# A change to a kernel

A Trainium2 kernel in Tile. Each change is traced through the code before it is run; then its result is given, and at the end why.

## The inputs

From the reference program:

~~~python
D_MODEL = 1024
BATCH = 1
SEQ = 512
DEPTH = 2
GRID_W = 64
CTX_LEN = 256
N_Q_HEADS = 8
N_KV_HEADS = 2
HEAD_DIM = 64
ATTN_WIDTH = N_Q_HEADS * HEAD_DIM
KV_WIDTH = N_KV_HEADS * HEAD_DIM
Q_BLOCK = 128
ROPE_THETA = 10000.0
POOL_WINDOWS = (2, 4, 8, 16)
N_POOL_GROUPS = 4
POOL_GROUP_DIM = 128
POOL_WIDTH = N_POOL_GROUPS * POOL_GROUP_DIM
MIX_IN_WIDTH = ATTN_WIDTH + 2 * KV_WIDTH + POOL_WIDTH
MIX_OUT_WIDTH = ATTN_WIDTH + POOL_WIDTH
CONV_WIDTH = D_MODEL
CONV_K = 3
N_EXPERTS = 16
EXPERT_FF = 1024
CAPACITY_FACTOR = 2
NORM_EPS = 1e-6
DEEPNORM_ALPHA = (2 * DEPTH) ** 0.25
DEEPNORM_BETA = (8 * DEPTH) ** -0.25
kernel_name = 'hybrid_flow_trunk_gqa_pool_shortconv_ecmoe'
_drawn_inputs = setup_inputs
def setup_inputs(seed: int = 0) -> dict:
    key = jax.random.key(seed)
    ks = jax.random.split(key, 24)
    f32 = jnp.float32
    n_even = (DEPTH + 1) // 2
    n_odd = DEPTH // 2
    def dense(k, shape, fan_in, mult=1.0):
        return jax.random.normal(k, shape, f32) * (mult * fan_in ** -0.5)
    def gain(k, shape):
        return 1.0 + 0.02 * jax.random.normal(k, shape, f32)
    def small(k, shape):
        return 0.02 * jax.random.normal(k, shape, f32)
    return {
        'x': jax.random.normal(ks[0], (BATCH, SEQ, D_MODEL), f32),
        'c': jax.random.normal(ks[1], (BATCH, D_MODEL), f32),
        'ctx': jax.random.normal(ks[2], (BATCH, CTX_LEN, D_MODEL), f32),
        'c_ctx': jax.random.normal(ks[3], (D_MODEL,), f32),
        'w_mod': dense(ks[4], (DEPTH, D_MODEL, 6 * D_MODEL), D_MODEL, 0.5),
        'b_mod': 0.01 * jax.random.normal(ks[5], (DEPTH, 6 * D_MODEL), f32),
        'ln_mix_g': gain(ks[6], (DEPTH, D_MODEL)),
        'ln_mix_b': small(ks[7], (DEPTH, D_MODEL)),
        'ln_ffn_g': gain(ks[8], (DEPTH, D_MODEL)),
        'ln_ffn_b': small(ks[9], (DEPTH, D_MODEL)),
        'w_mix_in': dense(ks[10], (n_even, D_MODEL, MIX_IN_WIDTH), D_MODEL),
        'q_norm_g': gain(ks[11], (n_even, HEAD_DIM)),
        'k_norm_g': gain(ks[12], (n_even, HEAD_DIM)),
        'w_pool_grp': dense(ks[13], (n_even, N_POOL_GROUPS, POOL_GROUP_DIM, POOL_GROUP_DIM), POOL_GROUP_DIM),
        'pool_scale': gain(ks[14], (n_even, POOL_WIDTH)),
        'w_mix_out': dense(ks[15], (n_even, MIX_OUT_WIDTH, D_MODEL), MIX_OUT_WIDTH, DEEPNORM_BETA),
        'w_conv_in': dense(ks[16], (n_odd, D_MODEL, 3 * CONV_WIDTH), D_MODEL),
        'conv_w': dense(ks[17], (n_odd, CONV_K, CONV_WIDTH), CONV_K),
        'w_conv_out': dense(ks[18], (n_odd, CONV_WIDTH, D_MODEL), CONV_WIDTH, DEEPNORM_BETA),
        'w_router': dense(ks[19], (DEPTH, D_MODEL, N_EXPERTS), D_MODEL),
        'w_exp_gate': dense(ks[20], (DEPTH, N_EXPERTS, D_MODEL, EXPERT_FF), D_MODEL),
        'w_exp_up': dense(ks[21], (DEPTH, N_EXPERTS, D_MODEL, EXPERT_FF), D_MODEL),
        'w_exp_down': dense(ks[22], (DEPTH, N_EXPERTS, EXPERT_FF, D_MODEL), EXPERT_FF, DEEPNORM_BETA),
    }
def setup_inputs(seed=0):
    import zlib
    import numpy as np
    out = dict(_drawn_inputs(seed))
    spreads = {}
    factors = {'ctx': 8.0,
     'c_ctx': 7.531,
     'b_mod': 8.0,
     'q_norm_g': 8.0,
     'k_norm_g': 8.0,
     'pool_scale': 8.0}
    for name, (base, spread) in spreads.items():
        noise = np.random.default_rng([zlib.crc32(name.encode()), seed]).standard_normal(out[name].shape)
        drawn = base * np.exp(spread * noise) if base else spread * noise
        out[name] = __import__('jax').numpy.asarray(drawn.astype(out[name].dtype))
    for name, factor in factors.items():
        out[name] = (out[name] * factor).astype(out[name].dtype)
    return out
~~~

## The kernel

This version passes the check below. Parts that the changes do not touch are left out, as marked.

~~~python
from contextlib import ExitStack
import numpy as np
import concourse.bass as bass
import concourse.tile as tile
from concourse import mybir
F32 = mybir.dt.float32
F32R = mybir.dt.float32r
BF16 = mybir.dt.bfloat16
AF = mybir.ActivationFunctionType
ALU = mybir.AluOpType
AX = mybir.AxisListType
PSUM = bass.MemoryType.PSUM
P = 128
D = 1024
KO = D // P
S = 512
TT = S // P
C = 256
NH = 8
NKV = 2
HD = 64
KH = KO // 2
KEYS = S + C
KT = KEYS // P
NE = 16
CAP = 64
EPS = 1e-6
ALPHA = (2 * 2) ** 0.25
WIN = (2, 4, 8, 16)
NEG = -1.0
PAD = 8
PW = S + 2 * PAD
_C = {}
# ... lines 34 to 40 stand in the diff
NCONST = _const_layout()
def _const_array():
    a = np.zeros((P, NCONST), np.float32)
    def put(name, v):
        o, n = _C[name]
        a[:, o:o + n] = np.asarray(v, np.float32).reshape(P, n)
    put("ident", np.eye(P))
    put("tri", np.triu(np.ones((P, P))))
    t = np.arange(S)
    row = (t // 64).astype(np.float32)
    col = (t % 64).astype(np.float32)
    inv = (np.float32(10000.0) ** (-np.arange(0, 32, 2, dtype=np.float32) / np.float32(32))).astype(np.float32)
    ang = np.concatenate([row[:, None] * inv, col[:, None] * inv], -1).astype(np.float32)
    cos, sin = np.cos(ang).astype(np.float32), np.sin(ang).astype(np.float32)
    put("cos", np.concatenate([cos, cos], -1).reshape(TT, P, HD).transpose(1, 0, 2))
# ... lines 56 to 65 stand in the diff
    iv = np.ones((4, 16))
    for g, w in enumerate(WIN):
        for i in range(w // 2):
            iv[g, i] = 1.0 / (i + w // 2)
        for i in range(w // 2 - 1):
            iv[g, 8 + i] = 1.0 / (w - 1 - i)
    put("inv", np.broadcast_to(iv, (P, 4, 16)))
    return a
_V = {}
# ... lines 75 to 81 stand in the diff
NVEC = _vec_layout()
def _cols(v):
    v = np.asarray(v)
    return np.moveaxis(v.reshape(v.shape[:-1] + (KO, P)), -1, 0)
def _pk(w):
# ... lines 87 to 89 left out
def _side(w):
    return np.stack([_pk(v) for v in np.split(np.asarray(w), 2, 1)])
def _half(w):
    return np.ascontiguousarray(_pk(w).reshape(P, 2, KO // 2, -1).transpose(1, 0, 2, 3))
def _pack(inp):
    g = {k: np.asarray(v) for k, v in inp.items()}
    o = {}
    o["cst"] = _const_array()
    vec = np.empty((P, NVEC), np.float32)
    def put(name, v):
        a, n = _V[name]
        vec[:, a:a + n] = v.reshape(P, n)
    put("cond", np.stack([_cols(g["c"][0]), _cols(g["c_ctx"])], -1))
    put("bcol", _cols(g["b_mod"].reshape(2, 6, D)))
    put("lng", _cols(np.stack([g["ln_mix_g"][0], g["ln_ffn_g"][0], g["ln_mix_g"][1]])))
    put("lnb", _cols(np.stack([g["ln_mix_b"][0], g["ln_ffn_b"][0], g["ln_mix_b"][1]])))
# ... lines 106 to 111 stand in the diff
    o["x"] = np.ascontiguousarray(g["x"][0].reshape(TT, P, D).transpose(1, 0, 2))
    w = g["w_mod"].reshape(2, KO, P, 6, 4, 256)
    ss = np.stack([w[:, :, :, [0, 1]], w[:, :, :, [3, 4]]], 1)
    ss = ss.transpose(0, 1, 5, 3, 2, 4, 6).reshape(2, 2, 4, P, KO, 512)
    gt = g["w_mod"].reshape(2, KO, P, 6, 2, 512)[:, :, :, [2, 5]].transpose(0, 3, 4, 2, 1, 5)
    o["wmod"] = np.concatenate([ss[:, 0], gt[:, 0], ss[:, 1], gt[:, 1]], 1)
    o["bmod"] = np.ascontiguousarray(g["b_mod"])
    perm = np.concatenate([np.arange(0, HD, 2), np.arange(1, HD, 2)])
    w = g["w_mix_in"][0]
    qk = (np.arange(NH + NKV)[:, None] * HD + perm[None]).reshape(-1)
    o["wqkv"] = _half(np.concatenate([w[:, qk], w[:, 640:768]], 1))
# ... lines 123 to 126 left out
    ci = g["w_conv_in"][0].reshape(KO, P, 3, KO, P)
# ... lines 128 to 133 left out
class Trunk:
    def __init__(self, nc, tc, ins, out, ctx):
        self.nc, self.tc, self.ins, self.out, self.ctx = nc, tc, ins, out, ctx
# ... lines 137 to 143 left out
    def cv(self, name, rows=P):
        o, n = _C[name]
        return self.cst[:rows, o:o + n]
    def vv(self, name):
        o, n = _V[name]
        return self.vec[:, o:o + n]
    def block(self, b, dt=F32, n=4096):
        self.n += 1
        return self.base.tile([P, n], dt, tag=f"B{b}" if isinstance(b, int) else b, name=f"blk{b}_{self.n}")
    def load(self, b, src, n):
        t = self.block(b)
        self.nc.sync.dma_start(t[:, :n], src)
        return t
    def next_load(self, b):
        it = self.queue.pop(0) if self.queue else None
        if it:
            name, src, n = it
            self.w[name] = (self.load(b, src, n), b)
        else:
            self.freed.append(b)
    def rows(self):
        return self.base.tile([P, 512], F32, name="rows", tag="rows")
    def split(self, hi, lo, src, eng=None):
        nc = self.nc
        nc.scalar.copy(hi, src)
        (eng or nc.vector).tensor_tensor(lo, src, hi.bitcast(F32), ALU.subtract)
    def mm3(self, out, ah, al, bh, bl, start, stop):
        mm = self.nc.tensor.matmul
        mm(out, ah, bh, start=start, stop=False)
        mm(out, ah, bl, start=False, stop=False)
        mm(out, al, bh, start=False, stop=stop)
    def rsqrt(self, r, v, pool):
        nc = self.nc
        n = list(v.shape)
        t = pool.tile(n, F32, name="rs_t", tag="rs_t", bufs=2)
        nc.scalar.activation(t, v, AF.Ln)
        nc.scalar.activation(r, t, AF.Exp, scale=-0.5)
        self.newton(r, v, t)
    def newton(self, r, v, t):
        nc = self.nc
        if v.shape[1] == 1:
            nc.vector.scalar_tensor_tensor(t, r, v, r, ALU.mult, ALU.mult)
        else:
            nc.vector.tensor_tensor(t, r, r, ALU.mult)
            nc.vector.tensor_tensor(t, t, v, ALU.mult)
        nc.vector.tensor_scalar(t, t, -0.5, 1.5, ALU.mult, ALU.add)
        nc.vector.tensor_tensor(r, r, t, ALU.mult)
# ... lines 191 to 195 left out
    def ln_finish(self, lt, n_out, y, pool, on_act=False):
        nc = self.nc
        st, mv, s = lt
# ... lines 199 to 206 left out
    def ln_rows(self, layer, ffn, pool, scale=True):
# ... lines 208 to 216 left out
    def residual(self, tt, gb):
# ... lines 218 to 220 left out
        nc.gpsimd.tensor_tensor(a, a, gb[1], ALU.add)
    def bank(self, tag="sc", shape=(P, 512), name="p"):
        return self.ps.tile(list(shape), F32, tag=tag, name=f"{name}_{tag}", bufs=4 if tag == "sc" else 1)
    def mod_a(self, W, R, rows):
        nc = self.nc
        W = W.rearrange("p (k n) -> p k n", k=KO)
        for k in range(KO):
            c = 32 * (k % 4)
            nc.tensor.matmul(R[c:c + 32, :], self.condp[:, k, :], W[:, k], start=k < 4, stop=k >= 4)
        nc.scalar.copy(rows, R)
# ... lines 231 to 237 stand in the diff
        for s in range(dst.shape[1]):
            nc.vector.tensor_tensor(dst[:, s, :, 2 * j:2 * j + 2], p4[:, s], bias, ALU.add)
    def mod_item(self, layer, i, misc):
        nc = self.nc
        name = f"m{layer}_{i}"
        st = {}
        def first():
            W, b = self.w[name]
            st["rows"] = self.rows()
            self.mod_a(W, misc("mod_R"), st["rows"])
            self.next_load(b)
        def second():
            rows = st["rows"]
            g, j = divmod(i, 6)
            if j < 4:
                m = self.mlat[:, g]
                self.mod_cols(layer, g, j, rows, misc("mod_pc"), m[:, None])
                if j == 3:
                    self.fold(self.FG if g else self.NG, m, 2 * layer if g else 1)
                return
            hf = j - 4
            p_b = misc("mod_b")
            if g == 0:
                nc.tensor.matmul(p_b, self.cv("selb"), rows, start=True, stop=True)
                sl = self.m2b[:, hf * 512:(hf + 1) * 512]
                nc.vector.tensor_tensor(sl, p_b, sl, ALU.add)
            else:
                r = slice(64 * hf, 64 * hf + 64)
                nc.tensor.matmul(p_b[r, :], self.cv("selb")[:, 0:64], rows, start=True, stop=True)
                nc.vector.tensor_tensor(self.m5b[r, :], p_b[r, :], self.m5b[r, :], ALU.add)
        return first, second
# ... lines 269 to 276 left out
    def fold(self, GB, m, ln):
        nc = self.nc
        g = self.vv("lng")[:, ln * KO:(ln + 1) * KO]
        b = self.vv("lnb")[:, ln * KO:(ln + 1) * KO]
        nc.vector.tensor_scalar(m[:, 1], m[:, 1], 1.0, None, ALU.add)
        nc.vector.tensor_tensor(GB[:, 0], g, m[:, 1], ALU.mult)
        nc.vector.tensor_tensor(GB[:, 1], b, m[:, 1], ALU.mult)
        nc.vector.tensor_tensor(GB[:, 1], GB[:, 1], m[:, 0], ALU.add)
    def run(self):
        nc, tc, ctx, ins = self.nc, self.tc, self.ctx, self.ins
        self.base = base = ctx.enter_context(tc.tile_pool(name="base", bufs=1))
# ... lines 288 to 294 stand in the diff
        self.FG = base.tile([P, 2, KO], F32, name="FG")
        self.NG = base.tile([P, 2, KO], F32, name="NG")
        self.m5b = base.tile([P, 512], F32, name="m5b")
        self.slotT = base.tile([P, TT, NE], F32, name="slotT")
        self.gateT = base.tile([P, TT, NE], F32, name="gateT")
        self.smc = base.tile([P, 4], F32, name="smc")
        self.slotb = base.tile([NE, S], BF16, name="slotb")
        nc.gpsimd.memset(self.condp, 0.0)
        nc.scalar.activation(self.condp[:, :, 0:2], self.vv("cond").rearrange("p (k s) -> p k s", s=2), AF.Silu)
        nc.scalar.preload_act_table_set("natural_log_exp_and_others")
        def item(name, ap):
            pat = {3: "p a b -> p (a b)", 4: "p a b c -> p (a b c)"}[len(ap.shape)]
            return name, ap.rearrange(pat), int(np.prod(ap.shape[1:]))
        def experts(l):
            return [item(f"{n}{l}_{e}_{h}", ins["w" + n][l, e, h])
                    for e in range(NE) for n in ("g", "u", "d") for h in range(2)]
        ci = [item(f"ci{f}", ins["wci"][f]) for f in range(KO)]
        m = [[item(f"m{l}_{i}", ins["wmod"][l, i]) for i in range(12)] for l in range(2)]
# ... lines 313 to 319 stand in the diff
        self.moe(0)
        self.layer1_mixer()
        self.moe(1)
    def layer0_mixer(self):
        nc, tc, ins, base = self.nc, self.tc, self.ins, self.base
# ... lines 325 to 378 stand in the diff
                    return rows
                def mod0_cols(p, rows):
                    self.mod_cols(0, 0, p, rows, misc("mod_pc"), mc)
# ... lines 382 to 388 stand in the diff
                                                ALU.mult, ALU.add)
                        self.split(hi, lo, xx[:, k])
                def mm_q(k):
                    for t in range(TT):
                        sl = slice(t * P, (t + 1) * P)
                        self.mm3(psq[t], uH[:, k, sl], uL[:, k, sl], wr[:, k % 2, 0, 0:512], wr[:, k % 2, 1, 0:512],
                                 k == 0, k == KO - 1)
                def mm_kv(k):
                    for t in (4, 5, 0, 1, 2, 3):
                        hi, lo = (uH[:, k], uL[:, k]) if t < TT else (uc[:, k, 0], uc[:, k, 1])
                        sl = slice((t % TT) * P, (t % TT + 1) * P)
                        self.mm3(pskv[t // 2][:, t % 2], hi[:, sl], lo[:, sl], wr[:, k % 2, 0, 512:768],
# ... lines 401 to 407 stand in the diff
                    mm_q(2 * p)
                    mm_kv(2 * p)
                    prep(2 * p + 1)
                    if p < 3:
# ... lines 412 to 590 stand in the diff
                while size < w:
                    nxt = bufs[0]
                    bufs.reverse()
                    lo = 2 * size - 1
                    nc.gpsimd.tensor_tensor(nxt[:, lo:PW], cur[:, lo:PW], cur[:, lo - size:PW - size], ALU.add)
                    cur = nxt
                    size *= 2
                src = cur[:, PAD + w // 2 - 1:PAD + w // 2 - 1 + S]
                pin = pp[:, g, PAD:PAD + S]
                nc.vector.scalar_tensor_tensor(pd, src, 1.0 / w, pin, ALU.mult, ALU.subtract)
# ... lines 601 to 605 left out
            def pool_mm(g):
                pg = misc("p_g")
# ... lines 608 to 611 left out
            def norm(i, osb):
# ... lines 613 to 616 left out
                def fin():
                    p_r = misc("p_r")
# ... lines 619 to 622 left out
                    self.split(apH[:, i], apL[:, i], osb)
                return fin
            def pv(i, kt, p_o, pts):
                kv = i // 2
# ... lines 627 to 658 stand in the diff
                        nc.scalar.activation(pt, p_t, AF.Exp)
# ... lines 660 to 686 stand in the diff
        Y = H if layer == 0 else self.A
        wr = self.vv("wr").rearrange("p (l k e) -> p l k e", l=2, k=KO)[:, layer]
        misc = lambda name: self.bank(name=name)
        p_ls = [self.bank(q, (P, NE), "p_l") for q in "gu"]
        p_a = self.bank("d", (NE, S), "p_a")
        steps = [s for l, i in mods for s in self.mod_item(l, i, misc)]
        tail = [s for l, i in tail for s in self.mod_item(l, i, misc)]
        tmp = [sp[:, i * 512:i * 512 + 512] for i in range(2)]
        us = [sp[:, (2 + i) * 512:(3 + i) * 512].rearrange("p (k n) -> p k n", k=KH) for i in range(3)]
        work = sp[:NE, 5 * 512:6 * 512]
# ... lines 697 to 701 left out
        st = wk.tile([P, TT, 4, 6], F32, name="o_st")
        mvs = wk.tile([P, TT, 2], F32, name="o_mv")
        rr = wk.tile([P, TT, 3], F32, name="o_r")
# ... lines 705 to 708 left out
        def consts():
            pc = misc("p_cc")[:, 0:2 * NE].rearrange("p (a e) -> p a e", a=2)
# ... lines 711 to 716 left out
        def project(t, n0, n1):
            sl = slice(t * P, (t + 1) * P)
            p_y = self.bank(name="p_y")[:, 0:n1 - n0]
            o = 512 * (n0 // 512)
            for k in range(KO):
                wh, wl = (v[:, n0 - o:n1 - o] for v in w[n0 // 512][k])
# ... lines 723 to 829 left out
    def topk(self, layer, aff, work, steps):
        nc, tc = self.nc, self.tc
        ident = self.cv("ident")
        with tc.tile_pool(name=f"tk{layer}", bufs=1) as wk:
# ... lines 834 to 863 left out
    def moe(self, layer):
        nc, tc, ins = self.nc, self.tc, self.ins
        last = layer == 1
        H = self.H
        if layer == 0:
            self.A = self.base.tile([P, TT, D], F32, tag="A", name="A")
        A = self.A
        with tc.tile_pool(name=f"ex{layer}", bufs=2) as wk:
# ... lines 872 to 913 left out
                st = wk.tile([P, S], F32R, name="st")
                nc.vector.tensor_scalar(st, pb, self.cv("slot1"), None, ALU.is_equal)
# ... lines 916 to 1030 left out
        sl = slice(b * 256, b * 256 + 256)
        u = wk.tile([P, 2, 256], F32, name="u1t", tag="sel")
        pt = self.bank(shape=(P, 2, 256), name="p_tr")
# ... lines 1034 to 1053 left out
        raw = self.w[f"ci{f}"][0][:, :3072].rearrange("p (b k c) -> p b k c", b=3, k=KO)[:, (1, 2, 0)[b]]
# ... lines 1055 to 1058 left out
        nc, tc, ins, base = self.nc, self.tc, self.ins, self.base
        uH, uL = self.u1
        with tc.tile_pool(name="l1", bufs=1) as pool:
# ... lines 1062 to 1064 left out
            hx = base.tile([P, TT, D], F32, tag="H", name="H")
# ... lines 1066 to 1134 left out
    ins = {k: nc.dram_tensor(k, v.shape, mybir.dt.from_np(v.dtype), kind="ExternalInput").ap()
           for k, v in arrays.items()}
# ... lines 1137 to 1143 left out
~~~

## The check

Each version is built for the chip and then run in the instruction-level simulator with its race detector on. The run must end, and the outputs must be finite and agree with the reference within bounds. A version can fail by a data race, a semaphore race, a deadlock, NaN or inf, wrong values, a read of memory that it has not written, or a refusal by the build. The simulator fills memory that was never written with NaN and refuses most reads of bytes that still belong to an earlier tile. Tile gives a tile its slot at its first write; tiles of one tag take their slots in the order in which the code first writes them, while other ready work may be reordered; a deadlock over slots is found when the kernel is built. The race detector takes semaphore waits and drains, with what follows from them, as order. Queue order serves between TensorE's matmuls and transposes, except in the row-tile case below; on another engine it does not order a compute instruction's write after an earlier compute instruction's read, whatever the distance. It also counts as data races, when nothing orders them, two engines on one PSUM bank and 32-partition quadrant, reads included; two matmuls from different row tiles of one tiling mode into one bank and quadrant; and two Pool instructions in which different Q7 cores both read or both write the same 16 partitions, the cores being counted from each operand's start partition. A wait on an engine's compute instruction covers its earlier compute instructions. Most reads of SBUF or PSUM bytes last written under another tensor's name are refused, padding included.

## Change 1, to the kernel above

~~~diff
--- before.py
+++ after.py
@@ -34,7 +34,7 @@
 def _const_layout():
     off = 0
     for name, n in (("ident", P), ("tri", P), ("cos", TT * HD), ("sin", TT * HD), ("iota", CAP),
-                    ("slot1", 1), ("sel2", 2), ("selb", P), ("inv", 4 * 16)):
+                    ("slot1", 1), ("selb", P), ("inv", 4 * 16)):
         _C[name] = (off, n)
         off += n
     return off
@@ -56,10 +56,6 @@
     put("sin", np.concatenate([-sin, sin], -1).reshape(TT, P, HD).transpose(1, 0, 2))
     put("iota", np.broadcast_to(np.arange(1, CAP + 1), (P, CAP)))
     put("slot1", (np.arange(P) % CAP) + 1)
-    s2 = np.zeros((P, 2))
-    s2[0::32, 0] = 1
-    s2[1::32, 1] = 1
-    put("sel2", s2)
     sb = np.zeros((P, P))
     sb[0::32] = 1
     put("selb", sb)
@@ -75,7 +71,7 @@
 def _vec_layout():
     off = 0
     for name, n in (("cond", KO * 2), ("bcol", 2 * 6 * KO), ("lng", 3 * KO), ("lnb", 3 * KO),
-                    ("pscale", 4), ("convw", 3 * KO), ("wr", 2 * KO * NE)):
+                    ("pscale", 4), ("convw", 3 * KO), ("wr", 2 * KO * NE), ("sel2", 2)):
         _V[name] = (off, n)
         off += n
     return off
@@ -106,6 +102,10 @@
     put("pscale", g["pool_scale"][0].reshape(4, P).T)
     put("convw", np.moveaxis(_cols(g["conv_w"][0]), 1, 2))
     put("wr", np.stack([_pk(g["w_router"][l]) for l in range(2)], 1))
+    s2 = np.zeros((P, 2), np.float32)
+    s2[0::32, 0] = 1
+    s2[1::32, 1] = 1
+    put("sel2", s2)
     o["vec"] = vec
     o["xl"] = _pk(g["x"][0].T)
     o["xctx"] = _pk(g["ctx"][0].T)
@@ -231,7 +231,7 @@
     def mod_cols(self, layer, g, j, rows, pc, dst):
         nc = self.nc
         for b in range(4):
-            nc.tensor.matmul(pc[:, 2 * b:2 * b + 2], rows[:, b * P:(b + 1) * P], self.cv("sel2"),
+            nc.tensor.matmul(pc[:, 2 * b:2 * b + 2], rows[:, b * P:(b + 1) * P], self.vv("sel2"),
                              start=True, stop=True)
         bias = self.vv("bcol").rearrange("p (l i k) -> p l i k", l=2, i=6)[:, layer, 3 * g:3 * g + 2, 2 * j:2 * j + 2]
         p4 = pc[:, 0:8].rearrange("p (t k s) -> p s t k", t=2, k=2)
@@ -288,7 +288,6 @@
         self.cst = base.tile([P, NCONST], F32, name="cst")
         self.vec = base.tile([P, NVEC], F32, name="vec")
         nc.sync.dma_start(self.vec, ins["vec"])
-        nc.sync.dma_start(self.cst, ins["cst"])
         self.condp = base.tile([P, KO, 32], F32, name="condp")
         self.identb = base.tile([NE, NE], BF16, name="identb")
         self.mlat = base.tile([P, 2, 2, KO], F32, name="mlat")
@@ -313,7 +312,7 @@
         wco = [item(f"wco{h}", ins["wco"][h]) for h in range(2)]
         self.item, self.mitems = item, m
         self.w, self.freed = {}, []
-        self.queue = (m[0][4:] + m[1][:1] + [None] + m[1][1:4] + experts(0) + ci[:4] + [None] * 4
+        self.queue = (m[0][4:] + [None] * 2 + m[1][:4] + experts(0) + ci[:4] + [None] * 4
                       + m[1][4:6] + [ci[4]] + m[1][6:8] + ci[5:7] + m[1][8:10] + [ci[7]] + wco + m[1][10:]
                       + experts(1))
         self.layer0_mixer()
@@ -325,54 +324,68 @@
         ident = self.cv("ident")
         with ExitStack() as st:
             pool = st.enter_context(tc.tile_pool(name="l0", bufs=1))
+            ps = st.enter_context(tc.tile_pool(name="l0ps", bufs=1, space=PSUM))
+            bk = lambda tag, name, n=512, bufs=1: ps.tile([P, n], F32, tag=tag, name=name, bufs=bufs)
+            misc = lambda name: bk("misc", name)
             wgrp = pool.tile([P, 4, P], F32, name="wgrp")
             identr = pool.tile([P, P], F32R, name="identr")
             ones = pool.tile([P, 1], F32, name="ones")
+            zero = pool.tile([P, 1], F32, name="zero")
             mc = pool.tile([P, 2, 2, KO], F32, name="mc")
             kH = pool.tile([P, NKV, KEYS], F32R, name="kH")
             kL = pool.tile([66, NKV, KEYS], F32R, name="kL")
             v = pool.tile([P, KT, NKV * HD], F32, name="v")
+            ms = [pool.tile([P, TT, P], F32R, name=f"ms{i}") for i in range(2)]
+            junk = pool.tile([P, KEYS], BF16, name="junk")
+            nmx = pool.tile([P, NH, TT], F32, name="nmx")
+            sm = pool.tile([P, NH, TT], F32, name="sm")
+            ri = pool.tile([P, NH, TT], F32, name="ri")
             with ExitStack() as s2:
                 qp = s2.enter_context(tc.tile_pool(name="l0q", bufs=1))
                 gq = qp.tile([P, 2 * HD], F32, name="gq")
+                khl = qp.tile([P, 2 * KT, P], F32R, name="khl")
+                ssk, rk, tk = (qp.tile([P, 2 * KT], F32, name=f"k_{i}") for i in range(3))
+                ssq, rq, tq = (qp.tile([P, TT, NH], F32, name=f"q_{i}") for i in range(3))
                 nc.gpsimd.dma_start(gq, ins["qkg"].broadcast_to([P, 2 * HD]))
                 nc.gpsimd.dma_start(wgrp, ins["wgrp"])
                 nc.gpsimd.memset(ones, 1.0)
+                nc.gpsimd.memset(zero, 0.0)
                 mi = self.mitems[0]
                 ld = lambda b, it: self.load(b, it[1], it[2])
-                xl = ld(4, self.item("", ins["xl"]))
-                xk = ld(5, self.item("", ins["xctx"]))
-                ps = s2.enter_context(tc.tile_pool(name="l0ps", bufs=1, space=PSUM))
-                psq = [ps.tile([P, 512], F32, name=f"psq{t}") for t in range(TT)]
-                pskv = [ps.tile([P, 2, 256], F32, name=f"pskv{t}") for t in range(3)]
-                misc = lambda name: ps.tile([P, 512], F32, tag="misc", name=name)
-                wq = [None, None]
+                xl, xk = self.block(4), self.block(5)
+                wq = [self.block(1), None]
+                xl3 = xl.rearrange("p (k n) -> p k n", k=KO)
+                xk3 = xk[:, :KO * C].rearrange("p (k n) -> p k n", k=KO)
+                wq3 = lambda h: wq[h][:, :KH * 768].rearrange("p (k n) -> p k n", k=KH)
+                def load_pair(p):
+                    k = slice(2 * p, 2 * p + 2)
+                    if p == 2:
+                        wq[1] = self.block(2)
+                    kk = slice(2 * p % KH, 2 * p % KH + 2)
+                    nc.sync.dma_start(xl3[:, k], ins["xl"][:, k])
+                    nc.sync.dma_start(wq3(p // 2)[:, kk], ins["wqkv"][p // 2][:, kk])
+                    nc.sync.dma_start(xk3[:, k], ins["xctx"][:, k])
                 wm = [None] * 4
                 wm[0] = ld(0, mi[0])
-                wq[0] = ld(1, self.item("", ins["wqkv"][0]))
+                load_pair(0)
+                nc.sync.dma_start(self.cst, ins["cst"])
                 wm[1] = ld(3, mi[1])
-                tab = qp.tile([P, 2, 2, TT, HD], F32, name="tab")
+                load_pair(1)
+                psq2 = [bk("S", f"psq{i}", 1024, 2) for i in range(2)]
+                psq = [psq2[t // 2][:, (t % 2) * 512:(t % 2) * 512 + 512] for t in range(TT)]
+                pskv = [bk("T", "pskv0", bufs=2), bk("T", "pskv1", bufs=2), bk("o", "pskv2")]
+                pskv = [q.rearrange("p (t n) -> p t n", t=2) for q in pskv]
                 nc.vector.tensor_copy(self.identb, self.cv("ident", NE)[:, 0:NE])
                 nc.vector.tensor_copy(identr, ident)
                 for kv in range(NKV):
                     nc.vector.tensor_copy(kL[64:66, kv, :], ones[64:66, :].to_broadcast([2, KEYS]))
-                cs = self.cv("cos").rearrange("p (t i) -> p t i", t=TT)
-                sn = self.cv("sin").rearrange("p (t i) -> p t i", t=TT)
-                nc.vector.tensor_scalar(gq[:, 0:HD], gq[:, 0:HD], HD ** -0.5, None, ALU.mult)
-                for a in range(2):
-                    ga = gq[:, a * HD:(a + 1) * HD]
-                    nc.vector.tensor_tensor(tab[:, a, 0], cs, ga[:, None, :].to_broadcast([P, TT, HD]), ALU.mult)
-                    for e in range(2):
-                        o = slice(32 * e, 32 * e + 32)
-                        x = slice(32 - 32 * e, 64 - 32 * e)
-                        nc.vector.tensor_tensor(tab[:, a, 1, :, o], sn[:, :, o],
-                                                ga[:, None, x].to_broadcast([P, TT, 32]), ALU.mult)
+                for m in ms:
+                    nc.gpsimd.tensor_copy(m.rearrange("p t c -> p (t c)"), zero.to_broadcast([P, TT * P]))
+                nc.gpsimd.tensor_scalar(gq[:, 0:HD], gq[:, 0:HD], HD ** -0.5, None, ALU.mult)
                 uH = self.block(6, F32R).rearrange("p (k n) -> p k n", k=KO)
                 uL = self.block(7, F32R).rearrange("p (k n) -> p k n", k=KO)
                 uc = base.tile([P, KO, 2, C], F32R, tag="A", name="uc")
                 wr = base.tile([P, 2, 2, 768], F32R, tag="H", name="wring")
-                xl3 = xl.rearrange("p (k n) -> p k n", k=KO)
-                xk3 = xk[:, :KO * C].rearrange("p (k n) -> p k n", k=KO)
                 def mod0(p):
                     rows = self.rows()
                     self.mod_a(wm[p], misc("mod_R"), rows)
@@ -382,7 +395,7 @@
                     sc = mc[:, :, 1, 2 * p:2 * p + 2]
                     nc.vector.tensor_scalar(sc, sc, 1.0, None, ALU.add)
                 def prep(k):
-                    w = wq[k // KH][:, :KH * 768].rearrange("p (k n) -> p k n", k=KH)[:, k % KH]
+                    w = wq3(k // KH)[:, k % KH]
                     self.split(wr[:, k % 2, 0], wr[:, k % 2, 1], w)
                     for s, (xx, hi, lo) in enumerate(((xl3, uH[:, k], uL[:, k]), (xk3, uc[:, k, 0], uc[:, k, 1]))):
                         nc.vector.tensor_scalar(xx[:, k], xx[:, k], mc[:, s, 1, k:k + 1], mc[:, s, 0, k:k + 1],
@@ -401,7 +414,7 @@
                                  wr[:, k % 2, 1, 512:768], k == 0 and t % 2 == 0, k == KO - 1 and t % 2 == 1)
                 rows = mod0(0)
                 wm[2] = ld(0, mi[2])
-                wq[1] = ld(2, self.item("", ins["wqkv"][1]))
+                load_pair(2)
                 mod0_cols(0, rows)
                 for p in range(4):
                     prep(2 * p)
@@ -412,179 +425,180 @@
                         rows = mod0(p + 1)
                         if p == 0:
                             wm[3] = ld(3, mi[3])
+                            load_pair(3)
                         if p == 1:
-                            wp = ld(1, self.item("", ins["wp"]))
-                            wmo = [ld(0, self.item("", ins["wmo"][0])), None]
-                        if p == 2:
-                            wmo[1] = ld(3, self.item("", ins["wmo"][1]))
-                    mm_q(2 * p + 1)
-                    if p < 3:
+                            wp = ld(0, self.item("", ins["wp"]))
+                        mm_q(2 * p + 1)
                         mod0_cols(p + 1, rows)
-                    mm_kv(2 * p + 1)
-                self.next_load(2)
-                x = base.tile([P, TT, D], F32, tag="H", name="H")
-                self.H = x
-                pp = x.rearrange("p t d -> p (t d)")[:, 0:4 * PW].rearrange("p (g n) -> p g n", g=4)
-                nc.gpsimd.memset(pp[:, :, 0:PAD], 0.0)
-                nc.gpsimd.memset(pp[:, :, PAD + S:], 0.0)
-                qs = base.tile([P, NH, S], F32R, tag="A", name="qs")
-                wph, wpl = (self.block(b, F32R).rearrange("p (k n) -> p k n", k=KO) for b in (4, 5))
+                        mm_kv(2 * p + 1)
+                wph, wpl = (self.block(b, F32R).rearrange("p (k n) -> p k n", k=KO) for b in (1, 3))
                 wp3 = wp.rearrange("p (k n) -> p k n", k=KO)
                 for k in range(KO):
                     self.split(wph[:, k], wpl[:, k], wp3[:, k])
-                bq = self.block(1, F32R)
+                self.next_load(0)
+                mm_kv(KO - 1)
+                mm_q(KO - 1)
+                s4, s5 = self.block(4), self.block(5)
+                tab = s4[:, 0:1024].rearrange("p (a b t d) -> p a b t d", a=2, b=2, t=TT)
+                kraw, ko, ksq = (s4[:, 1024 + 768 * i:1792 + 768 * i].rearrange("p (t h d) -> p t h d", t=KT, h=NKV)
+                                 for i in range(3))
+                kw = s4[:, 3328:3840].rearrange("p (t h d) -> p t h d", t=TT, h=NKV)
+                oq = s5[:, 0:2048].rearrange("p (t h d) -> p t h d", t=TT, h=NH)
+                wo, sq = (s5[:, 2048 + 1024 * i:3072 + 1024 * i].rearrange("p (t h d) -> p t h d", t=2, h=NH)
+                          for i in range(2))
+                cs = self.cv("cos").rearrange("p (t i) -> p t i", t=TT)
+                sn = self.cv("sin").rearrange("p (t i) -> p t i", t=TT)
+                half = lambda e: slice(32 * e, 32 * e + 32)
+                for a in (1, 0):
+                    ga = gq[:, a * HD:(a + 1) * HD]
+                    nc.gpsimd.tensor_tensor(tab[:, a, 0], cs, ga[:, None, :].to_broadcast([P, TT, HD]), ALU.mult)
+                    for e in range(2):
+                        nc.gpsimd.tensor_tensor(tab[:, a, 1, :, half(e)], sn[:, :, half(e)],
+                                                ga[:, None, half(1 - e)].to_broadcast([P, TT, 32]), ALU.mult)
+                bq = self.block(2, F32R)
                 qm = bq[:, 0:2048].rearrange("p (b h t) -> p b h t", b=2, h=2)
                 qhl = bq[:, 2048:4096].rearrange("p (b h c) -> p b h c", b=2, h=NH)
+                qs = base.tile([P, NH, S], F32R, tag="A", name="qs")
+                x = base.tile([P, TT, D], F32, tag="H", name="H")
+                self.H = x
+                hx = x.rearrange("p t d -> p (t d)")
+                pp = hx[:, 0:4 * PW].rearrange("p (g n) -> p g n", g=4)
+                nc.gpsimd.memset(pp[:, :, 0:PAD], 0.0)
+                nc.gpsimd.memset(pp[:, :, PAD + S:], 0.0)
                 def pbranch(g):
-                    pg = ps.tile([P, 512], F32, tag="misc", name="psp")
+                    pg = bk("T", "psp", bufs=2)
                     sl = slice(g * P, (g + 1) * P)
                     for k in range(KO):
                         self.mm3(pg, wph[:, k, sl], wpl[:, k, sl], uH[:, k], uL[:, k], k == 0, k == KO - 1)
                     nc.scalar.copy(pp[:, g, PAD:PAD + S], pg)
-                ss = qp.tile([P, 6, 10], F32, name="ss")
-                rr = qp.tile([P, 6, 10], F32, name="rr")
-                jk = qp.tile([P, HD], F32, name="jk")
-                nc.gpsimd.memset(ss, 1.0)
-                for t in (4, 5, 0, 1, 2, 3):
-                    pk = pskv[t // 2][:, t % 2]
-                    for h in range(10):
-                        if h < 8 and t >= TT:
-                            continue
-                        src = psq[t][:, h * HD:(h + 1) * HD] if h < 8 else pk[:, (h - 8) * HD:(h - 7) * HD]
-                        nc.scalar.activation(jk, src, AF.Square, accum_out=ss[:, t, h:h + 1])
-                    nc.scalar.copy(v[:, t, :], pk[:, 128:256])
-                khl = qp.tile([P, 2, P], F32R, name="khl")
-                chl = qp.tile([P, 4, P], F32R, name="chl")
-                def rope(t):
-                    pk = pskv[t // 2][:, t % 2]
-                    o = qp.tile([P, 10, HD], F32, name="o", bufs=2)
-                    w = qp.tile([P, 10, HD], F32, name="ow")
-                    for a, h0, h1, src in ((0, 0, 8, psq[t]), (1, 8, 10, pk[:, 0:128])):
-                        n = h1 - h0
-                        s3 = src.rearrange("p (h d) -> p h d", d=HD)
-                        tb = [tab[:, a, b, t][:, None, :].to_broadcast([P, n, HD]) for b in range(2)]
-                        nc.vector.tensor_tensor(o[:, h0:h1], s3, tb[0], ALU.mult)
-                        for e in range(2):
-                            d = slice(32 * e, 32 * e + 32)
-                            x = slice(32 - 32 * e, 64 - 32 * e)
-                            nc.vector.tensor_tensor(w[:, h0:h1, d], s3[:, :, x], tb[1][:, :, d], ALU.mult)
-                    nc.vector.tensor_tensor(o[:, 0:8], o[:, 0:8], w[:, 0:8], ALU.add)
-                    nc.gpsimd.tensor_tensor(o[:, 8:10], o[:, 8:10], w[:, 8:10], ALU.add)
-                    return o
-                def qk_fin(t, o):
-                    r = rr[:, t, :, None].to_broadcast([P, 10, HD])
-                    nc.vector.tensor_tensor(o[:, 0:8], o[:, 0:8], r[:, 0:8], ALU.mult)
-                    nc.gpsimd.tensor_tensor(o[:, 8:10], o[:, 8:10], r[:, 8:10], ALU.mult)
+                def r_norm(r, ss, t):
+                    nc.vector.tensor_scalar(ss, ss, 1.0 / HD, EPS, ALU.mult, ALU.add)
+                    nc.scalar.activation(t, ss, AF.Ln)
+                    nc.scalar.activation(r, t, AF.Exp, scale=-0.5)
+                    self.newton(r, ss, t)
+                for b in (2, 0, 1):
+                    nc.scalar.copy(kraw[:, 2 * b:2 * b + 2], pskv[b][:, :, 0:128].rearrange("p t (h d) -> p t h d", h=NKV))
+                nc.scalar.activation(ksq, kraw, AF.Square)
+                for b in (2, 0, 1):
+                    nc.scalar.copy(v[:, 2 * b:2 * b + 2, :], pskv[b][:, :, 128:256])
+                nc.vector.tensor_reduce(ssk, ksq.rearrange("p t h d -> p (t h) d"), AX.X, ALU.add)
+                tb = lambda i, n: tab[:, 1, i, :, None, :].to_broadcast([P, TT, NKV, HD])[..., n]
+                nc.gpsimd.tensor_tensor(ko[:, 0:TT], kraw[:, 0:TT], tb(0, slice(0, HD)), ALU.mult)
+                for e in range(2):
+                    nc.gpsimd.tensor_tensor(kw[..., half(e)], kraw[:, 0:TT, :, half(1 - e)], tb(1, half(e)), ALU.mult)
+                nc.gpsimd.tensor_tensor(ko[:, 0:TT], ko[:, 0:TT], kw, ALU.add)
+                nc.gpsimd.tensor_tensor(ko[:, TT:KT], kraw[:, TT:KT],
+                                        gq[:, None, None, HD:2 * HD].to_broadcast([P, 2, NKV, HD]), ALU.mult)
+                r_norm(rk, ssk, tk)
+                k3 = ko.rearrange("p t h d -> p (t h) d")
+                nc.gpsimd.tensor_tensor(k3, k3, rk[:, :, None].to_broadcast([P, 2 * KT, HD]), ALU.mult)
+                def q_rope(t):
+                    s3 = psq[t].rearrange("p (h d) -> p h d", d=HD)
+                    nc.scalar.activation(sq[:, t % 2], s3, AF.Square)
+                    tb = [tab[:, 0, i, t][:, None, :].to_broadcast([P, NH, HD]) for i in range(2)]
+                    nc.vector.tensor_tensor(oq[:, t], s3, tb[0], ALU.mult)
+                    for e in range(2):
+                        nc.vector.tensor_tensor(wo[:, t % 2, :, half(e)], s3[:, :, half(1 - e)], tb[1][:, :, half(e)],
+                                                ALU.mult)
+                    nc.vector.tensor_reduce(ssq[:, t], sq[:, t % 2], AX.X, ALU.add)
+                    nc.gpsimd.tensor_tensor(oq[:, t], oq[:, t], wo[:, t % 2], ALU.add)
+                def q_norm(t):
+                    nc.vector.tensor_tensor(oq[:, t], oq[:, t], rq[:, t, :, None].to_broadcast([P, NH, HD]), ALU.mult)
                     q = qhl[:, t % 2]
-                    self.split(q[:, :, 0:HD], q[:, :, HD:P], o[:, 0:8])
-                    nc.gpsimd.tensor_copy(khl[:, :, 0:HD], o[:, 8:10])
-                    nc.gpsimd.tensor_tensor(khl[:, :, HD:P], o[:, 8:10], khl[:, :, 0:HD].bitcast(F32), ALU.subtract)
-                def ctx_fin():
-                    kn = qp.tile([P, 2, NKV, HD], F32, name="kn", tag="ow")
-                    nc.vector.tensor_tensor(kn, pskv[2][:, :, 0:128].rearrange("p t (h d) -> p t h d", h=NKV),
-                                            rr[:, 4:6, 8:10, None].to_broadcast([P, 2, NKV, HD]), ALU.mult)
-                    k4 = kn.rearrange("p t h d -> p (t h) d")
-                    nc.vector.tensor_tensor(k4, k4, gq[:, None, HD:2 * HD].to_broadcast([P, 4, HD]), ALU.mult)
-                    self.split(chl[:, :, 0:HD], chl[:, :, HD:P], k4)
-                def put_k(pt, sl):
-                    nc.scalar.copy(kH[0:64, :, sl], pt[0:64])
-                    nc.scalar.copy(kH[64:128, :, sl], pt[0:64])
-                    nc.vector.tensor_copy(kL[0:64, :, sl], pt[64:128])
-                def ctx_trans():
-                    pt = ps.tile([P, 2, NKV, P], F32, tag="pskv2", name="ctr")
-                    for i in range(4):
-                        nc.tensor.matmul(pt[:, i // 2, i % 2], chl[:, i], identr, start=True, stop=True)
+                    self.split(q[:, :, 0:HD], q[:, :, HD:P], oq[:, t])
+                def k_trans(i):
+                    pt = bk("o", "ktr").rearrange("p (t h c) -> p t h c", t=2, h=NKV)
                     for t in range(2):
-                        o = S + t * P
-                        put_k(pt[:, t], slice(o, o + P))
-                def qk_trans(t):
+                        for h in range(NKV):
+                            nc.tensor.matmul(pt[:, t, h], khl[:, 4 * i + 2 * t + h], identr, start=True, stop=True)
+                    d = lambda a: a[:, :, 2 * i * P:(2 * i + 2) * P].rearrange("p h (t c) -> p t h c", t=2)
+                    nc.scalar.copy(d(kH[0:64]), pt[0:64])
+                    nc.vector.tensor_copy(d(kH[64:128]), pt[0:64])
+                    nc.scalar.copy(d(kL[0:64]), pt[64:128])
+                def q_trans(t):
                     sl = slice(t * P, (t + 1) * P)
-                    pt = ps.tile([P, 2, P], F32, tag="pskv2", name="ktr")
-                    for i in range(2):
-                        nc.tensor.matmul(pt[:, i], khl[:, i], identr, start=True, stop=True)
-                    put_k(pt, sl)
                     for g in range(2):
-                        pt = ps.tile([P, 4, P], F32, tag=f"psq{t}" if g else "pskv2", name="qtr")
+                        pt = bk("misc" if g else "o", "qtr").rearrange("p (h c) -> p h c", h=4)
                         for i in range(4):
                             nc.tensor.matmul(pt[:, i], qhl[:, t % 2, 4 * g + i], identr, start=True, stop=True)
                         if g:
                             nc.scalar.copy(qs[:, 4 * g:4 * g + 4, sl], pt)
                         else:
                             nc.vector.tensor_copy(qs[:, 4 * g:4 * g + 4, sl], pt)
-                o0 = rope(0)
-                ssf, rrf = (a.rearrange("p t h -> p (t h)") for a in (ss, rr))
-                nc.vector.tensor_scalar(ssf, ssf, 1.0 / HD, EPS, ALU.mult, ALU.add)
-                self.rsqrt(rrf, ssf, qp)
-                ctx_fin()
+                def s_tile(h, t):
+                    kv = h // 4
+                    sl = slice(t * P, (t + 1) * P)
+                    p_s = bk("S", "p_s", 1024, 2)[:, 0:KEYS]
+                    for a, b in ((0, 512), (512, KEYS)):
+                        nc.tensor.matmul(p_s[:, a:b], qs[:, h, sl], kH[:, kv, a:b], start=True, stop=False)
+                        nc.tensor.matmul(p_s[:, a:b], qs[0:64, h, sl], kL[0:64, kv, a:b], start=False, stop=True)
+                    nc.vector.tensor_reduce(nmx[:, h, t:t + 1], p_s, AX.X, ALU.max, negate=True)
+                    nc.scalar.activation(junk, p_s, AF.Exp, bias=nmx[:, h, t:t + 1], accum_out=sm[:, h, t:t + 1])
                 pbranch(0)
-                ctx_trans()
-                for t in range(TT):
-                    o1 = rope(t + 1) if t < 3 else None
-                    qk_fin(t, o0)
-                    o0 = o1
-                    if t < 3:
-                        pbranch(t + 1)
-                    qk_trans(t)
-            self.attention(pool, identr, kH, kL, v, pp, wgrp, qs, qm)
-        A0 = self.apH, self.apL
-        self.H = x
-        nc.gpsimd.dma_start(x, ins["x"])
-        w = [[], []]
-        for h, (bh, bl) in ((0, (5, 1)), (1, ("A", 0))):
-            raw = wmo[h].rearrange("p (k n) -> p k n", k=KO)
-            wh, wl = (self.block(q, F32R).rearrange("p (k n) -> p k n", k=KO) for q in (bh, bl))
-            for k in range(KO):
-                w[h].append((wh[:, k], wl[:, k]))
-                self.split(*w[h][k], raw[:, k])
-        self.next_load(3)
+                q_rope(0)
+                q_rope(1)
+                self.split(khl[:, :, 0:HD], khl[:, :, HD:P], k3)
+                pair = lambda a, t: a[:, t:t + 2].rearrange("p t h -> p (t h)")
+                r_norm(*(pair(a, 0) for a in (rq, ssq, tq)))
+                q_norm(0)
+                pbranch(1)
+                q_norm(1)
+                q_trans(0)
+                for i in (2, 0, 1):
+                    k_trans(i)
+                q_rope(2)
+                q_rope(3)
+                q_trans(1)
+                pbranch(2)
+                r_norm(*(pair(a, 2) for a in (rq, ssq, tq)))
+                q_norm(2)
+                for t in range(2):
+                    for h in range(2):
+                        s_tile(h, t)
+                q_trans(2)
+                q_norm(3)
+                q_trans(3)
+                pbranch(3)
+            self.attention(pool, ps, identr, kH, kL, v, pp, wgrp, qs, qm, ms, nmx, sm, ri, s_tile)
         self.ps = self.ctx.enter_context(tc.tile_pool(name="sums", bufs=1, space=PSUM))
         with tc.tile_pool(name="l0m", bufs=1) as wk:
-            self.mix_out(0, *A0, w, self.b6, wk, [(1, i) for i in range(2)], [(1, 2), (1, 3)],
-                         ((5, 1), (0, 4, 7), (6,)))
-    def attention(self, pool, identr, kH, kL, v, pp, wgrp, qs, qm):
+            self.mix_out(0, self.apH, self.apL, self.wmix, self.b6, wk, [(1, 0), (1, 1)], [(1, 2), (1, 3)],
+                         ((0, 3), (2, 1, 7), (6,)))
+    def x_load(self):
+        self.H = self.base.tile([P, TT, D], F32, tag="H", name="H")
+        self.nc.gpsimd.dma_start(self.H, self.ins["x"])
+    def attention(self, pool, ps, identr, kH, kL, v, pp, wgrp, qs, qm, ms, nmx, sm, ri, s_tile):
         nc, tc, ins, base = self.nc, self.tc, self.ins, self.base
         ident = self.cv("ident")
+        bk = lambda tag, name, n=512, bufs=1: ps.tile([P, n], F32, tag=tag, name=name, bufs=bufs)
+        misc = lambda name: bk("misc", name)
         self.b6 = b6 = self.block(6)
         ptv = b6[:, 0:3072].rearrange("p (b n) -> p b n", b=6)
         apL = self.apL = self.block(7, F32R).rearrange("p (k n) -> p k n", k=KO)
-        apH = self.apH = self.block(4, F32R).rearrange("p (k n) -> p k n", k=KO)
+        apH = self.apH = self.block(1, F32R).rearrange("p (k n) -> p k n", k=KO)
+        self.next_load(3)
+        wmo = [self.load(b, self.item("", ins["wmo"][h])[1], 4096).rearrange("p (k n) -> p k n", k=KO)
+               for h, b in ((0, 4), (1, 5))]
         self.load_gates(0, b6[:, 3072:4096])
-        self.next_load(5)
         hx = self.H.rearrange("p t d -> p (t d)")
         wa, wb = (hx[:, (4 + i) * PW:(5 + i) * PW] for i in range(2))
         pd = hx[:, 6 * PW:6 * PW + S]
-        with tc.tile_pool(name="l0a", bufs=1) as wk, tc.tile_pool(name="l0ps_c", bufs=1, space=PSUM) as ps:
-            zero = wk.tile([P, 1], F32, name="zero")
-            nc.gpsimd.memset(zero, 0.0)
-            ms = []
-            for i in range(2):
-                m = wk.tile([P, TT, P], F32R, name=f"ms{i}")
-                nc.gpsimd.tensor_copy(m.rearrange("p t c -> p (t c)"), zero.to_broadcast([P, TT * P]))
-                ms.append(m)
-            misc = lambda name: ps.tile([P, 512], F32, tag="misc", name=name)
-            nmx = wk.tile([P, NH, TT], F32, name="nmx")
-            sm = wk.tile([P, NH, TT], F32, name="sm")
-            ri = wk.tile([P, NH, TT], F32, name="ri")
-            def s_tile(h, t):
-                kv = h // 4
-                sl = slice(t * P, (t + 1) * P)
-                p_s = ps.tile([P, KEYS], F32, tag="S", name="p_s", bufs=2)
-                for a, b in ((0, 512), (512, KEYS)):
-                    nc.tensor.matmul(p_s[:, a:b], qs[:, h, sl], kH[:, kv, a:b], start=True, stop=False)
-                    nc.tensor.matmul(p_s[:, a:b], qs[0:64, h, sl], kL[0:64, kv, a:b], start=False, stop=True)
-                nc.vector.tensor_reduce(nmx[:, h, t:t + 1], p_s, AX.X, ALU.max, negate=True)
-                junk = wk.tile([P, KEYS], BF16, name="junk")
-                nc.scalar.activation(junk, p_s, AF.Exp, bias=nmx[:, h, t:t + 1], accum_out=sm[:, h, t:t + 1])
-            def m_rows(h):
-                b = (h // 2) % 2
+        self.wmix = [[], []]
+        def w_tiles(h, blocks):
+            t = [base.tile([P, KO, 512], F32R, tag=b, name=f"wmo{h}{b}") for b in blocks]
+            self.wmix[h] = [(t[0][:, k], t[1][:, k]) for k in range(KO)]
+        with tc.tile_pool(name="l0a", bufs=1) as wk:
+            def m_prep(h):
                 m = ms[h % 2]
-                nc.gpsimd.tensor_copy(qm[0:64, b, h % 2], qs[0:64, h])
+                nc.gpsimd.tensor_copy(qm[0:64, (h // 2) % 2, h % 2], qs[0:64, h])
                 nc.vector.tensor_copy(m[:, :, 64], nmx[:, h, :])
                 nc.vector.tensor_tensor(m[:, :, 65], nmx[:, h, :], m[:, :, 64].bitcast(F32), ALU.subtract)
+            def m_rows(h):
+                m = ms[h % 2]
                 p_m = misc("p_m")
                 for t in range(TT):
                     nc.tensor.matmul(p_m[:, t * P:(t + 1) * P], m[:, t, :], identr, start=True, stop=True)
-                nc.scalar.copy(qm[64:66, b, h % 2], p_m[64:66])
+                nc.scalar.copy(qm[64:66, (h // 2) % 2, h % 2], p_m[64:66])
             def pool_group(g):
                 w = WIN[g]
                 cur, size, bufs = pp[:, g], 1, [wa, wb]
@@ -627,32 +641,37 @@
                 for a in range(2):
                     nc.tensor.matmul(p_o[64 * a:64 * a + 64], v[:, kt, kv * HD:(kv + 1) * HD], pts[a],
                                      start=kt == 0, stop=kt == KT - 1)
-            def s_list(i):
-                return [(2 * i + a, t) for a in range(2) for t in range(TT)]
-            for ht in s_list(0):
-                s_tile(*ht)
-            m_rows(0)
-            m_rows(1)
-            late = []
-            lag = None
-            pi = 4
             def end_pair(i, p_o):
                 osb = wk.tile([P, 512], F32, name="osb", bufs=2)
                 nc.scalar.copy(osb, p_o)
                 return norm(i, osb)
+            s_tile(0, 2)
+            s_tile(0, 3)
+            m_prep(0)
+            s_tile(1, 2)
+            s_tile(1, 3)
+            m_prep(1)
+            late = []
+            mods = [self.mod_item(0, i, misc) for i in range(4, 12)]
+            first = mods.pop(0)
+            first[0]()
+            m_rows(0)
+            first[1]()
+            m_rows(1)
+            lag = None
             for i in range(4):
-                todo = s_list(i + 1) if i < 3 else []
+                todo = [(2 * i + 2 + a, t) for a in range(2) for t in range(TT)] if i < 3 else []
                 p_o = None
                 kv = i // 2
                 pool_group(i)
-                for _ in range(2):
-                    late += self.mod_item(0, pi, misc)
-                    pi += 1
+                for _ in range(3 if i < 2 else 1):
+                    if mods:
+                        late += mods.pop(0)
                 for kt in range(KT):
                     sl = slice(kt * P, (kt + 1) * P)
                     pts = []
                     for a in range(2):
-                        p_t = ps.tile([P, 512], F32, tag="T", name="p_t", bufs=2)
+                        p_t = bk("T", "p_t", bufs=2)
                         nc.tensor.matmul(p_t, kH[:, kv, sl], qs[:, 2 * i + a], start=True, stop=False)
                         nc.tensor.matmul(p_t, kL[0:66, kv, sl], qm[0:66, i % 2, a], start=False, stop=True)
                         pt = ptv[:, (2 * kt + a) % 6]
@@ -660,27 +679,42 @@
                         pts.append(pt)
                     for _ in range(2):
                         if todo:
-                            s_tile(*todo.pop(0))
+                            h, t = todo.pop(0)
+                            s_tile(h, t)
+                            if t == TT - 1:
+                                m_prep(h)
                     if lag:
                         li, lkt, lpts = lag
                         if lkt == 0:
-                            p_o = ps.tile([P, 512], F32, tag="o", name="p_o")
+                            p_o = bk("o", "p_o")
                         pv(li, lkt, p_prev if lkt == KT - 1 else p_o, lpts)
                         if lkt == KT - 1:
                             late.insert(0, end_pair(li, p_prev))
                     lag = (i, kt, pts)
                     if kt == 3:
                         pool_mm(i)
+                        if i == 3:
+                            self.x_load()
                     if kt >= 4 and i < 3:
                         m_rows(2 * i + 2 + kt - 4)
-                    if kt not in (0, 3) and late:
+                    if late:
                         late.pop(0)()
+                    if i == 3:
+                        if kt == 0:
+                            w_tiles(0, ("B0", "B3"))
+                        for k in ((0, 1), (2,), (3,), (4, 5), (6,), (7,))[kt]:
+                            self.split(*self.wmix[0][k], wmo[0][:, k])
                 p_prev = p_o
+            self.next_load(4)
             pv(*lag[:2], p_prev, lag[2])
             fin = end_pair(3, p_prev)
             while late:
                 late.pop(0)()
             fin()
+            w_tiles(1, ("A", "B2"))
+            for k in range(KO):
+                self.split(*self.wmix[1][k], wmo[1][:, k])
+            self.next_load(5)
     def mix_out(self, layer, aH, aL, w, sp, wk, mods, tail, free):
         nc, tc = self.nc, self.tc
         H, m2b, FG = self.H, self.m2b, self.FG
~~~

### Trace

1. Hunks in order.
- `sel2` moves from `cst` to the tail of `vec`, and `mod_cols` reads it there.
- The `cst` DMA moves behind `load_pair(0)`.
- The queue has two `None` directly after `m[0][4:]`.
- One PSUM pool `l0ps` now serves projection and attention, with tags S, T, o and misc. `ms`, `junk`, `nmx`, `sm`, `ri` and `zero` move to pool `l0`.
- `xl`, `xctx` and `wqkv` arrive by pairs of k. `wp` goes to B0, and `wph/wpl` to B1/B3.
- Q/K norm and RoPE are rewritten with scratch in B4/B5, `bq` in B2.
- Four score tiles run before attention. `m_rows` splits into `m_prep` and `m_rows`.
- The mod items are rescheduled. `wmo` loads into B4/B5 and splits into B0/B3 and A/B2. `x_load` moves into attention, and the `mix_out` free lists change.

2. Constants. `put("sel2", s2)` resolves to the `vec` version in `_pack`, with shape (128,2), before `o["vec"] = vec`. The matmul reads `self.vv("sel2")`, filled by the first DMA. Does anything read `cst` before its later DMA? `ident = self.cv("ident")` only makes a view. The first printed reads are the copies to `identb` and `identr`, both after `nc.sync.dma_start(self.cst, ins["cst"])`. `mod0(0)` needs only `condp`, from `vec`.

3. PSUM space. S is 1024 fp32 × 2 buffers = 4 banks, T is 2, o is 1, misc is 1: eight exactly. The pool belongs to `st`, which closes before `sums` opens. Each `psq[t]` is a 512-column half, hence one bank, so each start flag clears only its own bank. `pskv` keeps one start per bank, from `t % 2 == 0`.

4. SBUF space, in bytes. The visible old `l0` was 2048+512+32+128+6144+6144+3072 = 18080. Old `l0q` was gq 512, tab 4096, ss/rr/jk about 768, khl 1024, chl 2048, o 5120, ow 2560, rs_t about 512, or 16640. Sum 34720. New `l0` adds ms 4096, junk 1536, zero 32 and three tiles of 128: 24128. New `l0q` is 512+6144+192+384 = 7232. Sum 31360, below the old peak. During attention the same tiles merely sit in another pool. The space question closes by subtraction.

5. Paired loads. For p=0, k=0:2 and kk=0:2; p=1 gives 2:4 and 2:4; p=2 allocates B2 and gives k=4:6, kk=0:2; p=3 gives 6:8 and 2:4. `prep(0..3)` follows pairs 0 and 1. Pair 2 is issued before the loop and pair 3 in trip p=0, both ahead of `prep(4)` and `prep(6)`. Every slice is written before use.

6. Projection tail. Are some matmuls lost by indenting `mm_q(2 * p + 1)` under `if p < 3`? Trips 0 to 2 run k=1,3,5. Trip 3 runs prep(6), q/kv(6) and prep(7). After the loop come `mm_kv(KO - 1)` and `mm_q(KO - 1)`. All eight k values are present, with the stops at 7. Before them, wph writes B1, whose last old read is `prep(3)`, and wpl writes B3, whose wm[3] was read by `mod0(3)` in trip 2. `next_load(0)` follows the wp splits.

7. Scratch extents. B4: tab 0..1024, kraw 1024..1792, ko ..2560, ksq ..3328, kw 3328..3840. B5: oq 0..2048, wo ..3072, sq ..4096. No overlap. The xl and xk values are dead after prep(7). `kraw` is written for b=2,0,1, hence all six t, before `ksq`. RoPE signs and halves: `kw[half(e)]` takes `kraw[half(1-e)]` times sin[half e]·gain[half 1−e], as the old formula did. Context keys use gain alone. The norm factor commutes with the rotation. The Pool operands here are all SBUF; no PSUM operand reaches Pool, which the Trainium skill's PSUM page forbids. Its operands start at partition 0, so the Q7 cores line up.

8. Transposes. `khl` index 4i+2t+h equals 2(2i+t)+h of `k3`. For i=2, columns 512..768; i=0 and 1 cover 0..512. kH low, kH high and kL rows are each written; kL rows 64:66 come from ones. ACT and DVE both read the bank of `ktr`; Tile serializes same-bank pairs within a tensor. `q_trans(t)` uses `qhl[:, t % 2]`; q_norm(2) follows q_trans(0) and q_norm(3) follows q_trans(1), with dependencies tracked.

9. Slot order in PSUM. T: pskv0, pskv1, then psp; the pskv reads (`kraw`, `v`) stand before `pbranch(0)`. o: pskv2, then q_trans(0), then k_trans, each evacuated at once. S: the third tile p_s needs psq 0/1 read by q_rope(0),(1), and the fourth needs q_rope(2),(3). Both precede `s_tile`. No later writer is needed to release an earlier slot, so no cycle appears.

10. Early scores. The four tiles cover h=0,1 and t=0,1; q_trans(0), q_trans(1) and all k_trans are earlier. Then (0,2),(0,3), `m_prep(0)`, (1,2),(1,3), `m_prep(1)`: `nmx` is complete at each prep. In pair i=0, todo h=2 completes at kt=1 and h=3 at kt=3; `m_rows(2)` and `m_rows(3)` run at kt=4 and 5. Their qm index is 1 while matmuls read index 0. `ms` was zeroed in full, so no NaN enters the transpose.

11. Mod blocks by hand. m0_4 is in B0 and m0_5 in B3. Their firsts bring m0_6/B0 and m0_7/B3, then 8/9, then 10/11; the firsts of 10 and 11 pop the two `None`. Late steps: i=0 adds six and pops six. i=1 adds six plus one fin and pops six, leaving one. i=2 adds two plus a fin, so all four finish by kt=3. At i=3, kt=0 only the fin is popped. Thus B0 and B3 are dead when `w_tiles(0, ("B0", "B3"))` is written.

12. Remaining weights. The split list at i=3 covers k 0..7 by kt=5, then `next_load(4)` gets m1_0. A (qs) and B2 (qm) are split into after the last score and p_t reads. `next_load(5)` gets m1_1. The two mix_out mods bring m1_2 and m1_3, unless a freed block takes one, and `self.w` stores whichever block was used. Frees 0,3 / 2,1,7 / 6 plus 4,5 cover all eight blocks. `x_load` takes H after `pool_mm(3)`, and the printed later steps do not use the old H.

13. `self.freed` now holds [0,3] from layer 0, where the old run left [5]. Its consumer is left out. The old list also carried a leftover entry, but the printed lines do not settle how it is used.

14. New call forms: `[..., n]` after a broadcast, and two `None` indices. They give at most three free dimensions. Nothing printed contradicts their support.

15. Forecast: no certain fault was met. The riskiest new access is the wmix split over B0/B3 inside pair 3, closed by `for _ in range(3 if i < 2 else 1)` with one late pop per kt. The remaining doubt lies in the unseen consumer of `freed` and in builder forms. A pass is expected.

Verdict before the run: it passes the check (chance of passing: 77 in 100).

### Result

The version passed the check.

## Why change 1 passed

A near version deadlocked:

~~~text
DeadlockException: Deadlock detected!
Tile H_1574 (needed by I-1575, InstDMACopy from kernel.py::569) is waiting for a slot of tag 'H' (without tag= or offset=, a tile's tag is its name) of pool 'base' (bufs=1); all of that tag's slots are held by H_564.
Tile wmo0B0_1508 (needed by I-1510, InstTensorCopy from kernel.py::168) is waiting for a slot of tag 'B0' of pool 'base' (bufs=1); all of that tag's slots are held by blk0_28_1291.
Tile blk4_30_1618 (needed by I-1619, InstDMACopy from kernel.py::155) is waiting for a slot of tag 'B4' of pool 'base' (bufs=1); all of that tag's slots are held by blk4_22_850.
[cut]
~~~

From that version to this one:

~~~diff
--- before.py
+++ after.py
@@ -698,5 +698,5 @@
                     if kt >= 4 and i < 3:
                         m_rows(2 * i + 2 + kt - 4)
-                    if kt not in (0, 3) and late:
+                    if late:
                         late.pop(0)()
                     if i == 3:
~~~

The place most easily broken is the handover of B0 and B3 in attention. `w_tiles(0, ("B0", "B3"))` and its first splits are written at i=3, kt=0, so no reader of the mod weights in those blocks may be left behind work that waits for these splits; in this version every one of them is written earlier. `if late:` ensures it with one pop in each of the six kt steps. Left over after i=0 are 0 steps; after i=1, 6+1-6 = 1; i=2 starts from 1+2+1 = 4 and empties at kt=3. At i=3, kt=0 only the `fin` of pair 2 is queued, and it is popped before the split.

With `if kt not in (0, 3) and late:` there are four pops per pair. The leftovers are 2, then 2+6+1-4 = 5, then 5+2+1-4 = 4: both steps of items 10 and 11. Item 10's weights are in B0 and its `mod_a` comes after the split that needs B0. Hence `wmo0B0_1508` waits on `blk0_28_1291`. `blk4_30_1618` waits on `blk4_22_850`, the raw `wmo` block that the stuck splits read. That H is held through instructions queued behind the stuck split is likely; the message is cut.

That slots of one tag are granted in written order comes from the check's description. That a slot is released only after all accessors of its tile is how Tile works, and both fit the message. The near version gives no program, so nothing reaches a chip.

The trace in hindsight. Step 11 decided it: it counted six pops in i=0, one step left after i=1, four gone by kt=3 of i=2, and only the `fin` at i=3. Step 15 named the same handover and its pop per kt, the line whose near form deadlocks.

Recounted: eight PSUM banks, 34720 against 31360 bytes, eight k values in the projection, the B0/B3 alternation, and freed [0,3] against [5].

Step 13 rested on the left-out consumer of `freed`, step 14 on an assumption about the builder's view forms, and step 12's "unless a freed block takes one" on left-out lines of `mix_out`. The pass settles all three for the build and simulator.

To carry over. When deferred steps hold the last reads of a block that a later tile of the same tag takes over, count additions and pops per trip, and check that the queue has no such reader left where the new tile is first written.
